# Transformer layer: ALiBi attention, gated linear attention, squared-ReLU MLP, gated embedding

A Trainium2 kernel in Tile, and a series of changes to it. Each change is traced through the code, then its result is given.

The kernel computes one layer for 512 tokens of width 1024, with the products of the large weights and of the ALiBi attention done by `mm3` as three matmuls over upper and lower F32R halves. Weight blocks are taken in the order of `stream`: `fetch()` issues the gpsimd DMA that fills a `whi` tile, and `convert()` queues a job that builds the lower half in a `wlo` tile by a scalar-engine copy and an accumulating gpsimd DMA. There are two exceptions. The first two blocks are loaded on the sync queue and split by `split_first`. For `w_glr`, `fetch()` fills `rawg` from the sync queue, and `low_rank` later writes both a `whi` and a `wlo` tile from it. `tick()` advances the generator jobs (norms, attention heads, gates) between groups of matmuls, so their instructions stand between those groups in the code order of each queue. `tc.manual_schedule()` keeps each engine in that code order, while Tile adds the waits for data and for slots: five `whi`, four `wlo`, two `acc` banks and six `aux` banks.

## The inputs

The reference program's inputs, by name, type and shape:

~~~text
x: float32 [1, 512, 1024]
p: float32 [1, 1, 512, 256]
norm_mix: float32 [1, 1024]
w_in: float32 [1, 1024, 8208]
gla_gate_w2: float32 [1, 16, 512]
gla_gate_b: float32 [1, 512]
gla_out_norm: float32 [1, 4, 256]
moba_q_norm: float32 [1, 128]
moba_k_norm: float32 [1, 128]
w_branch_a: float32 [1, 1024, 1024]
w_branch_b: float32 [1, 1024, 1024]
w_out: float32 [1, 1024, 1024]
norm_mlp: float32 [1, 1024]
w_up: float32 [1, 1024, 4096]
w_down: float32 [1, 4096, 1024]
norm_ple: float32 [1, 1024]
w_ple_gate: float32 [1, 1024, 1024]
w_ple: float32 [1, 256, 1024]
~~~

## The kernel

This version passes the check below.

~~~python
from contextlib import ExitStack
import concourse.bass as bass
import concourse.tile as tile
from concourse import mybir
from concourse._compat import with_exitstack
from concourse.masks import make_identity
F32 = mybir.dt.float32
F32R = mybir.dt.float32r
AF = mybir.ActivationFunctionType
ALU = mybir.AluOpType
PSUM = bass.MemoryType.PSUM
P = 128
T = 512
D = 1024
KT = D // P
NT = T // P
EPS = 1e-6
MH = 8
GH = 4
QSCALE = float(P) ** -0.5
C_MIX, C_MLP, C_PLE, C_ON, C_Q, C_K, C_B, NCOL = 0, 8, 16, 24, 32, 33, 34, 38
N_MQK, N_GQK, N_GR, N_GA, N_GB = 0, 16, 24, 32, 40
@with_exitstack
def kernel_body(ctx: ExitStack, tc: tile.TileContext, xT, pT, w_in, w_val, w_glr, w2, cols,
                      w_a, w_b, w_out, w_up, w_down, w_gate, w_ple, outT):
    nc = tc.nc
    const = ctx.enter_context(tc.tile_pool(name="const", bufs=1))
    big = ctx.enter_context(tc.tile_pool(name="big", bufs=1))
    wp = ctx.enter_context(tc.tile_pool(name="wp", bufs=3))
    tmp = ctx.enter_context(tc.tile_pool(name="tmp", bufs=2))
    accp = ctx.enter_context(tc.tile_pool(name="acc", bufs=2, space=PSUM))
    auxp = ctx.enter_context(tc.tile_pool(name="aux", bufs=6, space=PSUM))
    ctx.enter_context(tc.manual_schedule())
    uid = [0]
    def nm(s):
        uid[0] += 1
        return f"{s}_{uid[0]}"
    def f32(ap):
        return ap.bitcast(F32)
    def slot(tag, shape, dt=F32):
        return big.tile(shape, dt, tag=tag, name=nm(tag))
    ATT0 = 5
    NWARM = 8
    BUFS = {"e": 3, "s": 1}
    WHI, WLO = 5, 4
    def tt(tag, dt=F32):
        return tmp.tile([P, T], dt, tag=tag, name=nm(tag), bufs=BUFS.get(tag, 2))
    def bank(pool=auxp, tag="aux"):
        return pool.tile([P, T], F32, tag=tag, name=nm(tag))
    def c3(a):
        return a.rearrange("p (n c) -> p n c", c=P)
    V, A, G, PE = nc.vector, nc.scalar, nc.gpsimd, nc.tensor
    A.preload_act_table_set("natural_log_exp_and_others")
    col = const.tile([P, NCOL], F32, name="col")
    A.dma_start(out=col, in_=cols)
    def split(hi, lo, src, eng=None):
        A.activation(hi, src, AF.Copy)
        (eng or V).tensor_tensor(lo, src, f32(hi), ALU.subtract)
    def scaled_split(hi, lo, x, g):
        A.activation(hi, x, AF.Copy, scale=g)
        V.scalar_tensor_tensor(lo, x, g, f32(hi), ALU.mult, ALU.subtract)
    def mm3(ps, a, b, start=True, stop=True):
        PE.matmul(ps, a[0], b[0], start=start, stop=False)
        PE.matmul(ps, a[0], b[1], start=False, stop=False)
        PE.matmul(ps, a[1], b[0], start=False, stop=stop)
    jobs = []
    def spawn(gen, wait=0):
        jobs.append([gen, wait])
    def tick():
        due = []
        for j in list(jobs):
            if j[1] > 0:
                j[1] -= 1
            else:
                due.append(j)
        while due:
            again = []
            for j in due:
                try:
                    n = next(j[0])
                except StopIteration:
                    jobs.remove(j)
                    continue
                if n:
                    j[1] = n - 1
                else:
                    again.append(j)
            due = again
    def once(f):
        f()
        yield 1
    stream, raws, ready = [], [], []
    fetched = [0]
    ahead = [0]
    def fetch():
        if fetched[0] < len(stream):
            src = stream[fetched[0]]
            fetched[0] += 1
            if src.shape[2] == 16:
                raw = wp.tile(list(src.shape), F32, tag="rawg", name=nm("rawg"), bufs=1)
                nc.sync.dma_start(out=raw, in_=src)
                raws.append((raw, None))
                return
            hi = wp.tile(list(src.shape), F32R, tag="whi", name=nm("whi"), bufs=WHI)
            G.dma_start(out=hi, in_=src)
            raws.append((hi, src))
    def halves(hi, lo, src, eng=None):
        A.activation(hi, src, AF.Copy)
        yield 0
        (eng or V).tensor_tensor(lo, src, f32(hi), ALU.subtract)
    def low_rank(g1, g2, raw):
        g1, g2 = (g.rearrange("p k (n c) -> p k n c", c=16) for g in (g1, g2))
        for i in range(0, 8, 2):
            A.activation(g1[:, :, i], raw, AF.Copy)
            A.activation(g2[:, :, i], raw, AF.Copy)
        yield 0
        for i in range(0, 8, 2):
            V.tensor_tensor(g1[:, :, i + 1], raw, f32(g1[:, :, i]), ALU.subtract)
            V.tensor_scalar(g2[:, :, i + 1], raw, 0.0, None, ALU.mult)
    def lower_half(hi, lo, src):
        A.activation(lo, f32(hi), AF.Copy, scale=-1.0)
        yield 0
        G.dma_start(out=lo, in_=src, accum_op=ALU.add)
    def convert():
        if raws:
            x, src = raws.pop(0)
            lo = wp.tile([P, KT, P] if src is None else list(src.shape), F32R, tag="wlo",
                         name=nm("wlo"), bufs=WLO)
            if src is None:
                hi = wp.tile([P, KT, P], F32R, tag="whi", name=nm("whi"), bufs=WHI)
                job = low_rank(hi, lo, x)
            else:
                hi = x
                job = lower_half(hi, lo, src)
            ready.append((hi, lo))
            jobs.insert(0, [job, 0])
            ahead[0] += 1 if src is None else 0
            if src is None:
                return
            for _ in range(1 + ahead[0]):
                fetch()
            ahead[0] = 0
    def gemm_fm(n, act, evac, nu=1):
        for i in range(n):
            ps = bank(accp, "acc")
            for u in range(nu):
                w = ready.pop(0)
                for half in range(2):
                    for k in range(4 * half, 4 * half + 4):
                        mm3(ps, (w[0][:, k], w[1][:, k]), act(8 * u + k),
                            u == 0 and k == 0, u == nu - 1 and k == KT - 1)
                    if half:
                        convert()
                    tick()
            evac(i, ps)
    def gemm_tm(act, evac, first=None):
        ps = [bank(accp, "acc"), bank(accp, "acc"), bank(), bank()]
        for u in range(4):
            w = first(u) if first else ready.pop(0)
            order = [(k, m) for k in range(2) for m in range(NT)]
            if u == 3:
                order = [(k, m) for m in range(NT) for k in range(2)]
            for j, (k, m) in enumerate(order):
                a = act(2 * u + k)
                ms = slice(m * P, (m + 1) * P)
                mm3(ps[m], (a[0][:, ms], a[1][:, ms]), (w[0][:, k], w[1][:, k]),
                    u == 0 and k == 0, u == 3 and k == 1)
                if j == 3 or j == 7:
                    if j == 7:
                        convert()
                    tick()
                if u == 3 and k == 1:
                    evac(m, ps[m])
    def kt_of(hi, lo):
        return lambda k: (hi[:, k], lo[:, k])
    for g in range(2):
        for u in range(4):
            stream.append(w_val[g, u])
    for i in range(N_GQK):
        stream.append(w_in[i, 0])
    stream.append(w_glr)
    for g in range(2, 4):
        for u in range(4):
            stream.append(w_val[g, u])
    for i in range(N_GQK, N_GB):
        stream.append(w_in[i, 0])
        if i == N_GA + 7:
            stream += [w_a[j, 0] for j in range(8)]
    stream += [w_in[N_GB + j, 0] for j in range(8)]
    stream += [w_b[j, 0] for j in range(8)] + [w_out[j, 0] for j in range(8)]
    for half in range(2):
        stream += [w_up[16 * half + j, 0] for j in range(16)]
        stream += [w_down[j, 2 * half + u] for j in range(8) for u in range(2)]
    stream += [w_ple[0]] + [w_gate[j, 0] for j in range(8)] + [w_ple[1]]
    ident = const.tile([P, P], F32, name="ident")
    make_identity(nc, ident)
    onef = const.tile([P, P], F32, name="onef")
    G.memset(onef, 1.0)
    ones = {}
    for n in (D, P, 256):
        ones[n] = const.tile([P, P], F32R, name=f"ones{n}")
        V.tensor_scalar(ones[n], onef, 1.0 / n, None, ALU.mult)
    pre = bank()
    for _ in range(NWARM):
        PE.matmul(pre, ones[P], ones[P].rearrange("p (o c) -> p o c", o=1).to_broadcast([P, NT, P]),
                  start=True, stop=True)
    epsc = const.tile([P, 1], F32, name="epsc")
    V.memset(epsc, EPS)
    dist = const.tile([P, T], F32, name="dist")
    G.iota(dist, pattern=[[-1, T]], base=T - P, channel_multiplier=1,
           allow_small_or_imprecise_dtypes=True)
    G.affine_select(dist, dist, pattern=[[-1, T]], compare_op=ALU.is_ge, fill=1e36,
                    base=T - P, channel_multiplier=1)
    gq = const.tile([P, 1], F32, name="gq")
    gk = const.tile([P, 1], F32, name="gk")
    gon = const.tile([P, 8], F32, name="gon")
    def gains():
        V.tensor_scalar(gq, col[:, C_Q:C_Q + 1], 0.5 * QSCALE, None, ALU.mult)
        V.tensor_scalar(gk, col[:, C_K:C_K + 1], -0.5, None, ALU.mult)
        V.tensor_scalar(gon, col[:, C_ON:C_ON + 8], -0.5, None, ALU.mult)
    def mean_sq(sh, sl, n):
        ps = bank()
        PE.matmul(ps, ones[n], sh, start=True, stop=False)
        PE.matmul(ps, ones[n], sl, start=False, stop=True)
        return ps
    def rsqrt_m2(ps):
        y, w = tt("y"), tt("w")
        A.activation(y, ps, AF.Ln, bias=epsc)
        A.activation(y, y, AF.Exp, scale=-0.5)
        A.activation(w, y, AF.Square)
        yield 0
        V.scalar_tensor_tensor(w, ps, EPS, w, ALU.add, ALU.mult)
        V.scalar_tensor_tensor(y, w, -3.0, y, ALU.add, ALU.mult)
        return y
    def norm_end(r, s):
        sh, sl = tt("qh", F32R), tt("ql", F32R)
        split(sh, sl, s)
        yield 1
        ps = mean_sq(sh, sl, D)
        yield 1
        y = yield from rsqrt_m2(ps)
        V.tensor_scalar(r, y, -0.5, None, ALU.mult)
    def add_square(s, x, k):
        if k == 0:
            A.activation(s, x, AF.Square)
        else:
            q = tt("q2")
            A.activation(q, x, AF.Square)
            V.tensor_tensor(s, s, q, ALU.add)
    x0 = slot("a6", [P, KT, T])
    h_hi = slot("a0", [P, KT, T], F32R)
    h_lo = slot("a1", [P, KT, T], F32R)
    h = kt_of(h_hi, h_lo)
    R = const.tile([P, T], F32, tag="R", name="R0")
    rtok = const.tile([P, NT], F32, name="rtok")
    def load_x(k):
        nc.sync.dma_start(out=x0[:, k], in_=xT[:, k])
    first_w = []
    for u in range(2):
        raw = slot(f"c{u}", [P, 2, 512])
        hi = wp.tile([P, 2, 512], F32R, tag="whi", name=nm("whi"), bufs=WHI)
        lo = wp.tile([P, 2, 512], F32R, tag="wlo", name=nm("wlo"), bufs=WLO)
        for k in range(2):
            nc.sync.dma_start(out=raw[:, k], in_=stream[u][:, k])
            load_x(2 * u + k)
        first_w.append((raw, hi, lo))
    fetched[0] = 2
    for k in range(4, KT):
        load_x(k)
    for _ in range(3):
        fetch()
    def split_x(k):
        scaled_split(h_hi[:, k], h_lo[:, k], x0[:, k], col[:, C_MIX + k:C_MIX + k + 1])
    def split_first(u, k):
        raw, hi, lo = first_w[u]
        split(hi[:, k], lo[:, k], raw[:, k])
        split_x(2 * u + k)
    split_first(0, 0)
    split_first(0, 1)
    def first(u):
        if u == 0:
            split_first(1, 0)
            split_first(1, 1)
            return first_w[0][1:]
        if u == 1:
            split_x(4)
            split_x(5)
            convert()
            return first_w[1][1:]
        if u == 2:
            split_x(6)
            split_x(7)
            gains()
        return ready.pop(0)
    def first_norm():
        s = tt("s")
        for k in range(KT):
            add_square(s, x0[:, k], k)
            if k % 2:
                yield 1
        yield from norm_end(R, s)
        yield 1
        pt = bank()
        for i in range(NT):
            PE.transpose(pt[:, i * P:(i + 1) * P], R[:, i * P:(i + 1) * P], ident)
        yield 1
        V.tensor_copy(rtok, c3(pt)[:, :, 0])
        yield 4
        for i in range(NT):
            V.tensor_scalar(v[:, i], v[:, i], rtok[:, i:i + 1], None, ALU.mult)
            yield 1
    v = slot("a2", [P, NT, D])
    def v_evac(g):
        def f(m, ps):
            A.activation(v[:, m, g * T:(g + 1) * T], ps, AF.Copy)
        return f
    spawn(first_norm(), 6)
    gemm_tm(h, v_evac(0), first)
    gemm_tm(h, v_evac(1))
    ob_hi = slot("a4", [P, KT, T], F32R)
    ob_lo = slot("a5", [P, KT, T], F32R)
    qk = {}
    def qk_norm(hd, e, g, i):
        q2, sh, sl = tt("q2"), tt("qh", F32R), tt("ql", F32R)
        A.activation(q2, e, AF.Square)
        A.activation(sh, q2, AF.Copy)
        yield 0
        G.tensor_tensor(sl, q2, f32(sh), ALU.subtract)
        yield 1
        ps = mean_sq(sh, sl, P)
        yield 1
        y = yield from rsqrt_m2(ps)
        V.scalar_tensor_tensor(y, e, g, y, ALU.mult, ALU.mult)
        yield 1
        if i == 0:
            qk[hd] = slot(f"c{hd % 2}", [P, 4, T], F32R)
        yield from halves(qk[hd][:, i], qk[hd][:, i + 1], y, G)
    def qk_evac(i, ps):
        hd, isk = i // 2, i % 2
        e = tt("e")
        V.tensor_tensor(e, ps, R, ALU.mult)
        spawn(qk_norm(hd, e, gk if isk else gq, 2 * isk))
        if isk:
            spawn(attention(hd), ATT0)
    def attention(hd):
        qh, ql, kh, kl = (qk[hd][:, i] for i in range(4))
        ali = tt("s")
        V.tensor_scalar(ali, dist, 2.0 ** -(hd + 1), None, ALU.mult)
        vs = slot(f"v{hd % 2}", [P, 2, NT, P], F32R)
        split(vs[:, 0], vs[:, 1], v[:, :, hd * P:(hd + 1) * P], G)
        def score(i, ps, c):
            n = (i + 1) * P
            qs = slice(i * P, n)
            mm3(ps[:, c:c + n], (qh[:, qs], ql[:, qs]), (kh[:, :n], kl[:, :n]))
            return ps[:, c:c + n]
        def lower(i, sc):
            n = (i + 1) * P
            t = p[:, i, :n]
            mn = tmp.tile([P, 1], F32, tag="mn", name=nm("mn"), bufs=4)
            sm = tmp.tile([P, 1], F32, tag="sm", name=nm("sm"), bufs=4)
            V.tensor_tensor_reduce(t, sc, ali[:, T - n:], 1.0, 3e38, ALU.add, ALU.min, mn)
            return t, mn, sm
        def soften(t, mn, sm):
            A.activation(t, t, AF.Exp, bias=mn, scale=-1.0, accum_out=sm)
        def normalise(t, mn, sm):
            V.reciprocal(sm, sm)
            V.tensor_scalar(t, t, sm, None, ALU.mult)
        b0, b1 = bank(), bank()
        s3 = score(3, b0, 0)
        s2 = score(2, b1, 0)
        s0 = score(0, b1, 3 * P)
        yield 1
        p = slot(f"c{2 + hd % 2}", [P, NT, T])
        ts = [lower(*z) for z in ((3, s3), (2, s2), (0, s0))]
        b0 = bank()
        s1 = score(1, b0, 0)
        yield 0
        for t in ts:
            soften(*t)
        yield 1
        t1 = lower(1, s1)
        for t in ts:
            normalise(*t)
        yield 0
        soften(*t1)
        yield 1
        normalise(*t1)
        yield 1
        def turn(b, ps, c):
            for i in range(b, NT):
                PE.transpose(ps[:, c + (i - b) * P:c + (i - b + 1) * P], p[:, i, b * P:(b + 1) * P], ident)
            return ps[:, c:c + (NT - b) * P]
        b0, b1 = bank(), bank()
        p0 = turn(0, b0, 0)
        p1 = turn(1, b1, 0)
        p3 = turn(3, b1, 3 * P)
        yield 1
        pt = slot("a6", [P, 2 * NT, T], F32R)
        pth, ptl = pt[:, :NT], pt[:, NT:]
        for b, x in ((0, p0), (1, p1), (3, p3)):
            A.activation(pth[:, b, b * P:], x, AF.Copy)
        b0 = bank()
        p2 = turn(2, b0, 0)
        yield 0
        for b, x in ((0, p0), (1, p1), (3, p3)):
            V.tensor_tensor(ptl[:, b, b * P:], x, f32(pth[:, b, b * P:]), ALU.subtract)
        yield 1
        yield from halves(pth[:, 2, 2 * P:], ptl[:, 2, 2 * P:], p2)
        yield 1
        po = bank()
        for b in range(NT):
            s = slice(b * P, T)
            mm3(po[:, s], (vs[:, 0, b], vs[:, 1, b]), (pth[:, b, s], ptl[:, b, s]), b == 0, b == NT - 1)
        yield 1
        yield from halves(ob_hi[:, hd], ob_lo[:, hd], po)
    def load_w2():
        nonlocal w2s
        raw, w2s = tt("q2"), tt("qh", F32R)
        nc.sync.dma_start(out=raw, in_=w2)
        yield 3
        A.activation(w2s, raw, AF.Copy)
        yield 0
        V.tensor_tensor(w2s[64:96], raw[64:96], f32(w2s[64:96]), ALU.subtract)
    w2s = None
    spawn(load_w2(), 24)
    gemm_fm(16, h, qk_evac)
    ps = bank(accp, "acc")
    w = ready.pop(0)
    for half in range(2):
        for k in range(4 * half, 4 * half + 4):
            PE.matmul(ps, w[0][:, k], h_hi[:, k], start=k == 0, stop=False)
            PE.matmul(ps, w[1][:, k], h_lo[:, k], start=False, stop=k == KT - 1)
        if half:
            convert()
        tick()
    glf, glr = tt("e"), tt("ql", F32R)
    V.tensor_tensor(glf, ps, R, ALU.mult)
    def split_glr():
        A.activation(glr, glf, AF.Copy)
        yield 0
        V.tensor_tensor(glr[32:64], glf[32:64], f32(glr[32:64]), ALU.subtract)
    spawn(split_glr())
    gates = {}
    gv = aTs = Ss = None
    def gla_gate(hd):
        pz = bank()
        PE.matmul(pz, w2s[:, hd * P:(hd + 1) * P], glr, start=True, stop=True)
        yield 1
        E = slot(f"c{hd}", [P, 4, T])
        eq, ek, ei, el = (E[:, i] for i in range(4))
        B, dd, ls = ei, ek, eq
        bc = col[:, C_B + hd:C_B + hd + 1]
        A.activation(ls, pz, AF.Abs, bias=bc)
        V.tensor_scalar(el, pz, bc, 0.0, ALU.add, ALU.min)
        A.activation(ls, ls, AF.Exp, scale=-1.0)
        A.activation(ls, ls, AF.Ln, bias=1.0)
        yield 1
        V.tensor_tensor(el, el, ls, ALU.subtract)
        for c in range(NT):
            s = slice(c * P, (c + 1) * P)
            V.tensor_tensor_scan(B[:, s], onef, el[:, s], 0.0, ALU.mult, ALU.add)
        yield 1
        B3 = c3(B)
        V.tensor_tensor(c3(dd), B3, B3[:, :, P // 2 - 1:P // 2].to_broadcast([P, NT, P]), ALU.subtract)
        V.tensor_tensor(c3(el), B3, B3[:, :, P - 1:P].to_broadcast([P, NT, P]), ALU.subtract)
        yield 1
        it = 1.0 / 16.0
        A.activation(eq, dd, AF.Exp, scale=it)
        A.activation(ek, dd, AF.Exp, scale=-it)
        A.activation(ei, B, AF.Exp, scale=it)
        A.activation(el, el, AF.Exp, scale=-it)
        dec = tmp.tile([P, NT, 1], F32, tag="dec", name=nm("dec"), bufs=4)
        V.tensor_copy(dec, c3(ei)[:, :, P - 1:P])
        gates[hd] = E, dec
    def gates_job():
        for hd in range(GH):
            spawn(gla_gate(hd))
            yield 2
    def gv_evac(g):
        def f(m, ps):
            nonlocal gv
            if gv is None:
                gv = slot("a2", [P, NT, D])
            dst = gv[:, m, g * T:(g + 1) * T]
            if m % 2:
                V.tensor_scalar(dst, ps, rtok[:, m:m + 1], None, ALU.mult)
            else:
                A.activation(dst, ps, AF.Copy, scale=rtok[:, m:m + 1])
        return f
    def gla_evac(i, ps):
        hd, isk = i // 2, i % 2
        E = gates[hd][0]
        e = tt("e")
        a, b = (E[:, 1], E[:, 3]) if isk else (E[:, 0], E[:, 2])
        V.scalar_tensor_tensor(e, ps, 1.0 if isk else QSCALE, R, ALU.mult, ALU.mult)
        V.tensor_tensor(a, a, e, ALU.mult)
        G.tensor_tensor(b, b, e, ALU.mult)
        if isk:
            spawn(gla(hd), 1)
    def gla(hd):
        E, dec = gates[hd]
        qx, kx, qi, kl = (E[:, i] for i in range(4))
        nonlocal aTs, Ss
        if aTs is None:
            aTs, Ss = slot("v0", [P, 2, T]), slot("v1", [P, NT - 1, 256])
        aT = aTs[:, hd % 2]
        pa = bank()
        for c in range(NT):
            s = slice(c * P, (c + 1) * P)
            PE.matmul(pa[:, s], kx[:, s], qx[:, s], start=True, stop=True)
        pt = bank()
        for c in range(NT - 1):
            s = slice(c * P, (c + 1) * P)
            PE.transpose(pt[:, s], kl[:, s], ident)
        yield 1
        A.activation(aT, pa, AF.Copy)
        yield 0
        G.affine_select(c3(aT), c3(aT), pattern=[[0, NT], [1, P]], compare_op=ALU.is_ge, fill=0.0,
                        base=0, channel_multiplier=-1)
        klt = tt("s")
        n = (NT - 1) * P
        A.activation(klt[:, :n], pt[:, :n], AF.Copy)
        yield 1
        pk = [bank(), bank()]
        kv = []
        for c in range(NT - 1):
            kv.append(pk[c // 2][:, (c % 2) * 256:(c % 2 + 1) * 256])
            PE.matmul(kv[c], klt[:, c * P:(c + 1) * P], gv[:, c, hd * 256:(hd + 1) * 256],
                      start=True, stop=True)
        yield 1
        S = [Ss[:, c] for c in range(NT - 1)]
        A.activation(S[0], kv[0], AF.Copy)
        for c in range(1, NT - 1):
            V.scalar_tensor_tensor(S[c], S[c - 1], dec[:, c], kv[c], ALU.mult, ALU.add)
        yield 1
        po = []
        for e in range(2):
            po.append(bank())
            for c in range(NT):
                s = slice(c * P, (c + 1) * P)
                PE.matmul(po[e][:, s], gv[:, c, hd * 256 + e * P:hd * 256 + (e + 1) * P],
                          aT[:, s], start=True, stop=c == 0)
                if c:
                    PE.matmul(po[e][:, s], S[c - 1][:, e * P:(e + 1) * P], qi[:, s],
                              start=False, stop=True)
            yield 1
        s0, s1 = tt("q2"), tt("q2")
        A.activation(s0, po[0], AF.Square)
        A.activation(s1, po[1], AF.Square)
        for e in range(2):
            A.activation(o[:, 2 * hd + e], po[e], AF.Copy)
        yield 0
        V.tensor_tensor(s0, s0, s1, ALU.add)
        yield 1
        sh, sl = tt("qh", F32R), tt("ql", F32R)
        yield from halves(sh, sl, s0)
        yield 1
        ps = mean_sq(sh, sl, 256)
        yield 1
        y = yield from rsqrt_m2(ps)
        for e in range(2):
            i = 2 * hd + e
            V.scalar_tensor_tensor(o[:, i], o[:, i], gon[:, i:i + 1], y, ALU.mult, ALU.mult)
    o = slot("a6", [P, KT, T])
    spawn(gates_job(), 1)
    for g in range(2):
        gemm_tm(h, gv_evac(g))
    gemm_fm(8, h, gla_evac)
    oa = [None, None]
    def gr_evac(i, ps):
        e = tt("e")
        V.tensor_tensor(e, ps, R, ALU.mult)
        def rest():
            yield 1
            if oa[i // 4] is None:
                oa[i // 4] = [slot(t, [P, 4, T], F32R) for t in (("c0", "c1"), ("c2", "c3"))[i // 4]]
            y = tt("y")
            A.activation(y, e, AF.Sigmoid)
            yield 0
            V.tensor_tensor(y, y, e, ALU.mult)
            V.tensor_tensor(y, y, o[:, i], ALU.mult)
            yield 1
            hi, lo = oa[i // 4]
            yield from halves(hi[:, i % 4], lo[:, i % 4], y)
        spawn(rest())
    gemm_fm(8, h, gr_evac)
    def gate(box):
        def f(i, ps):
            if not box:
                box.append(slot("a2", [P, KT, T]))
            s = box[0][:, i]
            V.tensor_tensor(s, ps, R, ALU.mult)
            A.activation(s, s, AF.Sigmoid)
        return f
    ga, gb, yp = [], [], []
    def branch_a(i, ps):
        if not yp:
            yp.append(slot("a6", [P, KT, T]))
        V.tensor_tensor(yp[0][:, i], ps, ga[0][:, i], ALU.mult)
    gemm_fm(8, h, gate(ga))
    gemm_fm(8, lambda k: (oa[k // 4][0][:, k % 4], oa[k // 4][1][:, k % 4]), branch_a)
    x1h = [slot(f"c{g}", [P, 4, T]) for g in range(2)]
    for g in range(2):
        nc.sync.dma_start(out=x1h[g], in_=xT[:, 4 * g:4 * g + 4])
    x1 = [x1h[i // 4][:, i % 4] for i in range(KT)]
    gemm_fm(8, h, gate(gb))
    y_hi = slot("a0", [P, KT, T], F32R)
    y_lo = slot("a1", [P, KT, T], F32R)
    def branch_b(i, ps):
        e = tt("e")
        V.tensor_tensor(e, ps, gb[0][:, i], ALU.mult)
        V.tensor_tensor(e, e, yp[0][:, i], ALU.add)
        split(y_hi[:, i], y_lo[:, i], e)
    gemm_fm(8, kt_of(ob_hi, ob_lo), branch_b)
    h2_hi = slot("a4", [P, KT, T], F32R)
    h2_lo = slot("a5", [P, KT, T], F32R)
    R1 = const.tile([P, T], F32, tag="R", name="R1")
    s1 = tt("s")
    def out_evac(i, ps):
        V.tensor_tensor(x1[i], ps, x1[i], ALU.add)
        scaled_split(h2_hi[:, i], h2_lo[:, i], x1[i], col[:, C_MLP + i:C_MLP + i + 1])
        add_square(s1, x1[i], i)
        if i == KT - 1:
            spawn(norm_end(R1, s1))
    gemm_fm(8, kt_of(y_hi, y_lo), out_evac)
    h3_hi = h3_lo = s2 = R2 = None
    for half in range(2):
        ff = [slot(t, [P, KT, T], F32R) for t in ("a0", "a1", "a2", "a6")]
        def ff_of(k, ff=ff):
            return ff[2 * (k // 8)][:, k % 8], ff[2 * (k // 8) + 1][:, k % 8]
        def up_evac(i, ps, half=half, ff_of=ff_of):
            e = tt("e")
            if half or i:
                V.scalar_tensor_tensor(e, ps, 0.0, R1, ALU.max, ALU.mult)
            else:
                A.activation(e, ps, AF.Relu)
            def rest():
                if not half and not i:
                    yield 2
                    V.tensor_tensor(e, e, R1, ALU.mult)
                A.activation(e, e, AF.Square)
                split(*ff_of(i), e)
            spawn(rest())
        def down_evac(i, ps, half=half):
            nonlocal h3_hi, h3_lo, s2, R2
            V.tensor_tensor(x1[i], ps, x1[i], ALU.add)
            if not half:
                return
            if i == 0:
                h3_hi = slot("a4", [P, KT, T], F32R)
                h3_lo = slot("a5", [P, KT, T], F32R)
                R2 = const.tile([P, T], F32, tag="R", name="R2")
                s2 = tt("s")
            scaled_split(h3_hi[:, i], h3_lo[:, i], x1[i], col[:, C_PLE + i:C_PLE + i + 1])
            add_square(s2, x1[i], i)
            if i == KT - 1:
                spawn(norm_end(R2, s2))
        gemm_fm(16, kt_of(h2_hi, h2_lo), up_evac)
        gemm_fm(8, ff_of, down_evac, nu=2)
        if not half:
            p_raw = slot("c2", [P, 2, T])
            p_hl = slot("c3", [P, 4, T], F32R)
            nc.sync.dma_start(out=p_raw, in_=pT)
            spawn(once(lambda: split(p_hl[:, :2], p_hl[:, 2:], p_raw)), 12)
    mid = slot("a0", [P, KT, T])
    def gemm_ple(evac, n=4):
        w = ready.pop(0)
        for i in range(n):
            ps = bank(accp, "acc")
            ms = slice(i * P, (i + 1) * P)
            for k in range(2):
                mm3(ps, (w[0][:, k, ms], w[1][:, k, ms]), (p_hl[:, k], p_hl[:, 2 + k]), k == 0, k == 1)
            if i == 3:
                convert()
            if i % 2:
                tick()
            evac(i, ps)
        return w
    def finish(i, e):
        V.tensor_tensor(e, e, x1[i], ALU.add)
        nc.sync.dma_start(out=outT[i * P:(i + 1) * P], in_=e)
    def ple0(i, ps):
        A.activation(mid[:, i], ps, AF.Copy)
    def ple_gate(i, ps):
        e = tt("e") if i < 4 else mid[:, i]
        V.tensor_tensor(e, ps, R2, ALU.mult)
        A.activation(e, e, AF.Sigmoid)
        def rest():
            V.tensor_tensor(e, e, mid[:, i], ALU.mult)
            finish(i, e)
        if i < 4:
            spawn(once(rest))
    def ple1(i, ps):
        e = mid[:, 4 + i]
        V.tensor_tensor(e, e, ps, ALU.mult)
        finish(4 + i, e)
    def ple_last(w):
        for c in range(2):
            s = slice(c * 256, (c + 1) * 256)
            ps = bank(accp, "acc")
            ms = slice(3 * P, 4 * P)
            for k in range(2):
                mm3(ps[:, :256], (w[0][:, k, ms], w[1][:, k, ms]), (p_hl[:, k, s], p_hl[:, 2 + k, s]),
                    k == 0, k == 1)
            e = mid[:, KT - 1, s]
            V.tensor_tensor(e, e, ps[:, :256], ALU.mult)
            V.tensor_tensor(e, e, x1[KT - 1][:, s], ALU.add)
            nc.sync.dma_start(out=outT[(KT - 1) * P:, s], in_=e)
    gemm_ple(ple0)
    gemm_fm(8, kt_of(h3_hi, h3_lo), ple_gate)
    ple_last(gemm_ple(ple1, 3))
def _columns(w):
    import numpy as np
    K, N = w.shape
    return np.ascontiguousarray(w.reshape(K // D, KT, P, N // P, P).transpose(3, 0, 2, 1, 4))
def _rows(w):
    import numpy as np
    K, N = w.shape
    return np.ascontiguousarray(w.reshape(K // 256, 2, P, N // T, T).transpose(3, 0, 2, 1, 4))
def kernel(**inputs):
    import numpy as np
    import concourse.bacc as bacc
    from concourse.bass_utils import run_bass_kernel_spmd
    a = {k: np.asarray(v) for k, v in inputs.items()}
    def kt(m):
        return np.ascontiguousarray(m.reshape(-1, P, m.shape[1]).transpose(1, 0, 2))
    w = a["w_in"][0]
    blocks = []
    for q, k, n in ((3088, 4112, MH), (0, 512, GH)):
        for hd in range(n):
            blocks += [w[:, q + P * hd:q + P * (hd + 1)], w[:, k + P * hd:k + P * (hd + 1)]]
    blocks += [w[:, 2064:3088], w[:, 6160:8208]]
    def vec(m):
        return m.reshape(-1, P).T
    arrays = {
        "xT": kt(a["x"][0].T),
        "pT": kt(a["p"][0, 0].T),
        "w_in": _columns(np.concatenate(blocks, axis=1)),
        "w_val": _rows(np.concatenate([w[:, 5136:6160], w[:, 1024:2048]], axis=1)),
        "w_glr": kt(w[:, 2048:2064]),
        "w2": np.concatenate([a["gla_gate_w2"][0]] * 6 + [np.zeros((32, T), np.float32)]),
        "cols": np.ascontiguousarray(np.concatenate(
            [vec(a["norm_mix"][0]), vec(a["norm_mlp"][0]), vec(a["norm_ple"][0]),
             vec(a["gla_out_norm"][0]), vec(a["moba_q_norm"][0]), vec(a["moba_k_norm"][0]),
             vec(a["gla_gate_b"][0])], axis=1)),
        "w_a": _columns(a["w_branch_a"][0]),
        "w_b": _columns(a["w_branch_b"][0]),
        "w_out": _columns(a["w_out"][0]),
        "w_up": _columns(a["w_up"][0]),
        "w_down": _columns(a["w_down"][0]),
        "w_gate": _columns(a["w_ple_gate"][0]),
        "w_ple": _rows(a["w_ple"][0])[:, 0],
    }
    nc = bacc.Bacc("TRN2", target_bir_lowering=False, num_devices=1)
    args = [nc.dram_tensor(f"in_{n}_dram", m.shape, F32, kind="ExternalInput").ap()
            for n, m in arrays.items()]
    args.append(nc.dram_tensor("out_0_dram", (D, T), F32, kind="ExternalOutput").ap())
    with tile.TileContext(nc) as tc:
        kernel_body(tc, *args)
    r = run_bass_kernel_spmd(nc, [{f"in_{n}_dram": m for n, m in arrays.items()}], core_ids=[0])
    return np.ascontiguousarray(r.results[0]["out_0_dram"].T).reshape(1, T, D)
~~~

## The check

Each version is built for the chip and then run in the instruction-level simulator with its race detector on. The run must end, and the outputs must be finite and agree with the reference within bounds. A version can fail by a data race (a PSUM bank conflict among them), a semaphore race, a deadlock, NaN or inf, wrong values, a read of memory that it has not written, or a refusal by the build. The simulator fills memory that was never written with NaN and refuses most reads of bytes that still belong to an earlier tile. Tile gives a tile its slot at its first write; tiles of one tag take their slots in the order in which the code first writes them, while other ready work may be reordered; a deadlock over slots is found when the kernel is built.

## Change 1, to the kernel above

~~~diff
--- before.py
+++ after.py
@@ -91,7 +91,6 @@
         yield 1
     stream, raws, ready = [], [], []
     fetched = [0]
-    ahead = [0]
     def fetch():
         if fetched[0] < len(stream):
             src = stream[fetched[0]]
@@ -134,12 +133,7 @@
                 job = lower_half(hi, lo, src)
             ready.append((hi, lo))
             jobs.insert(0, [job, 0])
-            ahead[0] += 1 if src is None else 0
-            if src is None:
-                return
-            for _ in range(1 + ahead[0]):
-                fetch()
-            ahead[0] = 0
+            fetch()
     def gemm_fm(n, act, evac, nu=1):
         for i in range(n):
             ps = bank(accp, "acc")
@@ -265,10 +259,11 @@
             load_x(2 * u + k)
         first_w.append((raw, hi, lo))
     fetched[0] = 2
-    for k in range(4, KT):
-        load_x(k)
-    for _ in range(3):
-        fetch()
+    load_x(4)
+    load_x(5)
+    fetch()
+    load_x(6)
+    load_x(7)
     def split_x(k):
         scaled_split(h_hi[:, k], h_lo[:, k], x0[:, k], col[:, C_MIX + k:C_MIX + k + 1])
     def split_first(u, k):
@@ -281,11 +276,11 @@
         if u == 0:
             split_first(1, 0)
             split_first(1, 1)
+            fetch()
             return first_w[0][1:]
         if u == 1:
             split_x(4)
             split_x(5)
-            convert()
             return first_w[1][1:]
         if u == 2:
             split_x(6)
~~~

The change drops `ahead`, makes every `convert()` fetch one block, cuts the three opening fetches to one plus one in `first(0)`, and removes the `convert()` from `first(1)`. Two things are to be checked: whether `ready` holds the right converted block at every `ready.pop(0)`, and whether the `whi` tile of `low_rank` finds a slot after the `fetch()` now made in the same `convert()`.

Number the entries of `stream` from 0. `raws` holds blocks 2 and 3 when the first `convert()` runs at `j == 7` of u = 0. It takes 2 and fetches 4; u = 1 takes 3 and fetches 5. `first(1)` returns `first_w[1][1:]` without a pop, so `first(2)` finds blocks 2 and 3 in `ready`. Each later block pops one and, until `stream` runs out, converts one, in `stream` order; only `gemm_ple(ple1, 3)` makes no `convert()`, and it uses the last block. Every pop gets its own block.

Block b therefore ends by converting b+2 and fetching b+4. The five `whi` slots cover b to b+4, so the DMA needs only block b−1 released. Block 24, `w_glr`, is fetched into `rawg`. The end of block 22 converts it and fetches 26; `whi` then holds 22, 23, 25 and 26, and the tile of `low_rank` is the fifth. Its only need is block 21, whose matmuls stand earlier on the tensor queue. `wlo` carries b, b+1 and b+2, three of four. No slot wait points at later code, so no circle forms.

Verdict: it passes the check.

Result: the version passed the check.

## Change 2, on top of change 1

~~~diff
--- before.py
+++ after.py
@@ -259,11 +259,10 @@
             load_x(2 * u + k)
         first_w.append((raw, hi, lo))
     fetched[0] = 2
-    load_x(4)
-    load_x(5)
-    fetch()
-    load_x(6)
-    load_x(7)
+    for k in range(4, KT):
+        load_x(k)
+    for _ in range(3):
+        fetch()
     def split_x(k):
         scaled_split(h_hi[:, k], h_lo[:, k], x0[:, k], col[:, C_MIX + k:C_MIX + k + 1])
     def split_first(u, k):
~~~

The change restores the loop that loads the rest of `x0` and then calls `fetch()` three times, while keeping the `fetch()` in `first(0)` and the one per `convert()`. Two things are to be checked: whether the `whi` write of `low_rank` can get a slot without waiting for matmuls that need later scalar-engine work, and whether each `lower_half` DMA can issue behind a `fetch()` before its block is used.

Number the entries of `stream` from 0. Blocks 2 to 5 are fetched early, so block b ends by converting b+2 and fetching b+6. Block 24, `w_glr`, takes no `whi` slot at its fetch. The end of i = 14 (block 22) converts 24 and fetches 28, which fills the slots with 23, 25, 26, 27 and 28. The first `A.activation(g1[:, :, i], raw, AF.Copy)` then waits for block 23, that is for all matmuls of i = 15.

The scalar queue is strict FIFO (the Trainium skill, PSUM — Partial Sum Buffer), and `jobs.insert(0, [job, 0])` puts this activation first in its tick. Halfway through i = 15, `turn(2, b0, 0)` of `attention(4)` needs a seventh `aux` bank. The six hold `po` of `attention(3)`, two of transposed `p`, two of `attention(5)` scores and the `mean_sq` of i = 13. All but the scores await scalar reads behind `low_rank`; the scores await `lower`, behind `low_rank`'s vector subtracts. The rest of i = 15 stands behind `turn`, so block 23 stays held.

`lower_half` of b+2 stands behind a fetch that needs only block b+1; that place holds.

Verdict: it deadlocks.

Result: the version deadlocked.

~~~text
DeadlockException: Deadlock detected!
Tile whi_293_1574 (needed by I-1577, InstActivation from kernel.py::113) is waiting for a slot of tag 'whi' of pool 'wp' (bufs=5); all of that tag's slots are held by whi_198_1121, whi_238_1306, whi_253_1387, whi_280_1494, whi_294_1575.
Tile aux_306_1646 (needed by I-1647, InstMatmult from kernel.py::385) is waiting for a slot of tag 'aux' of pool 'aux' (bufs=6); all of that tag's slots are held by aux_286_1532, aux_295_1586, aux_296_1587, aux_299_1601, aux_300_1602, aux_302_1614.
If the tiles on a line above must be live at the same time, raise bufs= for their tag or give some of them another tag.
  line 752, in kernel: with tile.TileContext(nc) as tc:
~~~

## Change 3, on top of change 1

~~~diff
--- before.py
+++ after.py
@@ -276,7 +276,6 @@
         if u == 0:
             split_first(1, 0)
             split_first(1, 1)
-            fetch()
             return first_w[0][1:]
         if u == 1:
             split_x(4)
~~~

The change removes the `fetch()` from `first(0)`, so that only one block beyond the two in `first_w` is requested before the first `convert()`. Two things are to be checked: whether `raws` holds a block at every `convert()` that a later `ready.pop(0)` relies on, and whether each `lower_half` and `low_rank` is ordered after the DMA that fills its `whi` or `rawg` tile.

Number the entries of `stream` from 0. The opening `fetch()` puts block 2 in `raws`. The `convert()` at `j == 7` of u = 0 pops 2 and fetches 3, that of u = 1 pops 3 and fetches 4, and each later call pops one and fetches one. `raws` holds exactly one block at every call until `stream` ends. Block b ends by converting b+2, so `first(2)` finds blocks 2 and 3 in `ready`, and every later pop finds two, or the last one.

From block 3 on, block n is fetched at the end of block n−3 and converted at the end of n−2. In `lower_half`, `A.activation(lo, f32(hi), AF.Copy, scale=-1.0)` reads the tile the fetch DMA writes, and the accumulating DMA writes the tile that activation wrote; Tile orders both pairs. `low_rank` reads `raw`, written by the `nc.sync` DMA, under the same tracking.

Slots add no wait on later work: a fetch of b+3 joins b, b+1 and b+2, and `low_rank` joins 22, 23 and 25, four of five. `wlo` carries three of four. Each wait points at earlier code.

Verdict: it passes the check.

Result: the version passed the check.

## Change 4, to the kernel above

~~~diff
--- before.py
+++ after.py
@@ -42,7 +42,7 @@
     ATT0 = 5
     NWARM = 8
     BUFS = {"e": 3, "s": 1}
-    WHI, WLO = 5, 4
+    WHI, WLO = 6, 4
     def tt(tag, dt=F32):
         return tmp.tile([P, T], dt, tag=tag, name=nm(tag), bufs=BUFS.get(tag, 2))
     def bank(pool=auxp, tag="aux"):
@@ -91,7 +91,6 @@
         yield 1
     stream, raws, ready = [], [], []
     fetched = [0]
-    ahead = [0]
     def fetch():
         if fetched[0] < len(stream):
             src = stream[fetched[0]]
@@ -134,12 +133,7 @@
                 job = lower_half(hi, lo, src)
             ready.append((hi, lo))
             jobs.insert(0, [job, 0])
-            ahead[0] += 1 if src is None else 0
-            if src is None:
-                return
-            for _ in range(1 + ahead[0]):
-                fetch()
-            ahead[0] = 0
+            fetch()
     def gemm_fm(n, act, evac, nu=1):
         for i in range(n):
             ps = bank(accp, "acc")
~~~

The change raises `WHI` from 5 to 6 and removes `ahead`, so that every `convert()`, that of `w_glr` included, makes exactly one `fetch()`. Two things are to be checked: whether the six `whi` slots fit in SBUF beside the other tiles, and whether the `whi` tile of `low_rank` gets a slot after that `fetch()` without waiting for matmuls that depend on work queued behind it.

A `whi` tile, `[P, KT, P]` or `[P, 2, 512]`, is 1024 four-byte elements, so 4 KiB per partition. With `WHI` at 6, pool `wp` needs 24 KiB for `whi`, 16 for `wlo` and 0.5 for `rawg`. Pool `big` needs 6 × 16 KiB for the `a` tags, 4 × 8 for `c0` to `c3` and 2 × 4 for `v0` and `v1`, 136 KiB. `const` needs about 6.7 KiB, mostly `dist`, `R` and five 512-byte matrices.

These three pools come to 183.2 KiB of the roughly 208 KiB usable per partition, which leaves less than 25. Pool `tmp` has `e` three times, `s` once, and `y`, `w`, `qh`, `ql` and `q2` twice: 14 tiles of 2 KiB, 28 KiB before `mn`, `sm` and `dec`. It does not fit.

The slot count itself closes. Counting blocks from 0, block b from 1 on ends by converting b+3 and fetching b+6. At block 21 the slots hold 21, 22, 23, 25, 26 and 27, and `low_rank` needs only block 21's matmuls, already queued. The memory sum fails whatever that order is.

Verdict: the build refuses it.

Result: the version was refused by the build.

~~~text
ValueError: Not enough space for pool "tmp" with 28.375 kb per partition, max_allocated=0 in MemoryType.SB. There was 24.53125 kb per partition left
  Pool allocated at kernel.py:30
  line 753, in kernel: kernel_body(tc, *args)
~~~

## Change 5, to the kernel above

~~~diff
--- before.py
+++ after.py
@@ -285,7 +285,6 @@
         if u == 1:
             split_x(4)
             split_x(5)
-            convert()
             return first_w[1][1:]
         if u == 2:
             split_x(6)
~~~

The change removes the `convert()` from `first(1)`, so conversion runs one block less ahead of the matmuls while the three opening fetches and `ahead` stay. Two things are to be checked: whether `ready` is non-empty and in `stream` order at every `ready.pop(0)`, and whether the fetches that `1 + ahead[0]` makes after `w_glr` find `whi` slots that no blocked work must release.

Number the entries of `stream` from 0. The three opening fetches put blocks 2, 3 and 4 in `raws`. At `j == 7`, u = 0 converts block 2 and u = 1 converts block 3; `first(1)` pops nothing from `ready`. `first(2)` then finds blocks 2 and 3, and afterwards each block pops one and, until `stream` runs out, ends by converting b+2. Appends follow `stream`, so every pop gets its own block.

Block b also fetches b+5. The five `whi` slots hold b to b+4, so that DMA waits for block b's own matmuls, which stand earlier on the tensor queue. Block 24, `w_glr`, goes to `rawg`. The end of block 22 converts it and returns with `ahead[0]` at 1; the slots hold 22, 23, 25 and 26, and `low_rank` takes the fifth.

The end of block 23 fetches twice. Block 27 joins 23, 24, 25 and 26 in the slot that block 22 left, and block 28 waits for block 23's matmuls, already queued. The end of block 24 fetches 29, which waits for block 24's. Every slot wait points at earlier code, so nothing can circle.

Verdict: it passes the check.

Result: the version passed the check.

## Change 6, on top of change 1

~~~diff
--- before.py
+++ after.py
@@ -281,6 +281,7 @@
         if u == 1:
             split_x(4)
             split_x(5)
+            convert()
             return first_w[1][1:]
         if u == 2:
             split_x(6)
~~~

The change puts a `convert()` back into `first(1)`, so conversion starts one block earlier, with one `fetch()` per `convert()` as before. Two things are to be checked: whether `raws` already holds the next block of `stream` when that `convert()` pops it, and whether five `whi` and four `wlo` slots cover the blocks then live, the tiles of `low_rank` included, without a circular wait.

Number the entries of `stream` from 0. Before the matmuls of u = 0, `raws` holds blocks 2 and 3. The `convert()` ending u = 0 pops 2 and fetches 4, leaving 3 and 4. The one in `first(1)` pops 3 and fetches 5, and the one ending u = 1 pops 4 and fetches 6. `raws` holds two blocks at each of these calls, in `stream` order, and `ready` holds 2, 3 and 4 when `first(2)` pops.

From block 1 on, block b ends by converting b+3 and fetching b+5. Five `whi` slots hold b to b+4, so the DMA waits for block b's matmuls, already on the tensor queue. `wlo` carries b to b+3, four of four.

Block 24, `w_glr`, sits in `rawg` and is converted at the end of block 21, together with the fetch of 26. `whi` then holds 21, 22, 23, 25 and 26, so `low_rank` waits for block 21's matmuls, which are queued before its activations. Its `wlo` tile joins 21, 22 and 23 as the fourth. No wait reaches forward in the code, so there is no circle.

Verdict: it passes the check.

Result: the version passed the check.
